# A change to a kernel

A Trainium2 kernel in Tile. Each change is traced through the code before it is run; then its result is given, and at the end why.

## The inputs

From the reference program:

~~~python
D_MODEL = 1024
BATCH = 1
SEQ = 1024
DEPTH = 1
N_GROUPS = 4
GROUP_W = D_MODEL // N_GROUPS
MIX_W = N_GROUPS * GROUP_W
HEADS = 4
HEAD_DIM = GROUP_W // HEADS
Q_BLOCK = 128
EPS = 1e-6
NSA_KV_DIM = HEAD_DIM
CMP_LEN = 32
CMP_STRIDE = 16
CMP_HIDDEN = 256
SLC_BLOCK = 64
SLC_TOPK = 16
WINDOW = 512
N_NSA_BRANCH = 3
DIFF_QK_DIM = HEAD_DIM // 2
DIFF_V_DIM = HEAD_DIM
RET_CHUNK = 128
SSM_HEAD_DIM = HEAD_DIM
SSM_HEADS = GROUP_W // SSM_HEAD_DIM
SSM_GROUPS = 2
SSM_STATE = 128
CONV_W = 4
CONV_CH = GROUP_W + 2 * SSM_GROUPS * SSM_STATE
SSM_CHUNK = 128
N_ALIBI_HEADS = 2 * HEADS
IN_W = sum(w for _, w in IN_LAYOUT)
kernel_name = "hymba_nsa_diff_retnet_ssd_trunk"
_first_inputs = setup_inputs
_narrow_inputs = setup_inputs
~~~

The reference program's inputs, by name, type and shape:

~~~text
x: float32 [1, 1024, 1024]
norm_w: float32 [1, 1024]
w_in: float32 [1, 1024, 3984]
w_out: float32 [1, 1024, 1024]
nsa_pe_k: float32 [1, 32, 64]
nsa_pe_v: float32 [1, 32, 64]
nsa_w_ck1: float32 [1, 2048, 256]
nsa_w_ck2: float32 [1, 256, 64]
nsa_w_cv1: float32 [1, 2048, 256]
nsa_w_cv2: float32 [1, 256, 64]
diff_lam_q1: float32 [1, 32]
diff_lam_k1: float32 [1, 32]
diff_lam_q2: float32 [1, 32]
diff_lam_k2: float32 [1, 32]
diff_subln_w: float32 [1, 64]
ret_gn_w: float32 [1, 256]
ssm_conv_w: float32 [1, 4, 768]
ssm_conv_b: float32 [1, 768]
ssm_dt_bias: float32 [1, 4]
ssm_A_log: float32 [1, 4]
ssm_D: float32 [1, 4]
ssm_norm_w: float32 [1, 256]
final_norm_w: float32 [1024]
~~~

## The kernel

This version passes the check below. Parts that the changes do not touch are left out, as marked.

~~~python
import math
from contextlib import ExitStack
import numpy as np
import concourse.bass as bass
import concourse.tile as tile
from concourse import mybir
from concourse._compat import with_exitstack
F32 = mybir.dt.float32
F32R = mybir.dt.float32r
BF16 = mybir.dt.bfloat16
AF = mybir.ActivationFunctionType
ALU = mybir.AluOpType
AX = mybir.AxisListType.X
PSUM = bass.MemoryType.PSUM
S = 1024
D = 1024
P = 128
NT = S // P
# ... lines 19 to 25 left out
OFF = {}
# ... lines 27 to 31 left out
    OFF[_n] = _o
    _o += _w
def shape_constants():
# ... lines 35 to 52 left out
    ret = np.concatenate([dec.reshape(P, -1), xi.reshape(P, -1), zeta, cd], axis=1)
# ... lines 54 to 65 left out
def merge(*streams):
    live = [[g, float(n), 0] for g, n in streams]
    while live:
        s = min(live, key=lambda e: e[2] / e[1])
        try:
            next(s[0])
            s[2] += 1
        except StopIteration:
            live.remove(s)
def run(g):
    for _ in g:
        pass
def chain(*gens):
    for g in gens:
        yield from g
@with_exitstack
def hybrid_trunk_kernel(ctx: ExitStack, tc: tile.TileContext, a, out, dbg=None):
    nc = tc.nc
    V, A, T, G, SP = nc.vector, nc.scalar, nc.tensor, nc.gpsimd, nc.sync
# ... lines 85 to 95 stand in the diff
    def sb(tag, shape, dt=F32):
        uid[0] += 1
        name = f"{tag}{uid[0]}"
        if tag in rings:
            return rings[tag].tile(shape, dt, name=name, padded_shape=[P] + list(shape[1:]))
        assert slots[tag], tag + " has no free slot"
        s = slots[tag].pop(0)
        t = s.tile(shape, dt, name=name)
        held[t.tensor.name] = (tag, s)
        return t
    def free(*tiles):
        for t in tiles:
            tag, s = held.pop(t.tensor.name)
# ... lines 109 to 115 stand in the diff
    def bc(ap, n):
        return ap[:, :, None].to_broadcast([ap.shape[0], ap.shape[1], n])
    tri = const("tri", [P, 3, P])
    SP.dma_start(tri, a["c_tri"].rearrange("p (a b) -> p a b", a=3))
    ident, tri_le, tri_gt = tri[:, 0, :], tri[:, 1, :], tri[:, 2, :]
# ... lines 121 to 124 left out
    for n, cnt in NVEC:
        vofs[n] = r
        src = a[n][0]
        if len(src.shape) == 1:
            src = src.rearrange("(r c) -> r c", c=P)
        elif src.shape[1] == 64:
            src = src.rearrange("(r two) c -> r (two c)", two=2)
        else:
            src = src.rearrange("w (r c) -> (w r) c", c=P)
# ... lines 134 to 143 left out
        xx = sb("P", [P, D])
# ... lines 145 to 148 left out
    pv = ps("mm", [P, P])
# ... lines 150 to 156 left out
    def rsqrt_mean(dst, ssq, n):
        V.tensor_scalar(dst, ssq, 1.0 / n, EPS, op0=ALU.mult, op1=ALU.add)
        G.tensor_tensor(dst, dst, mhalf[:, :dst.shape[-1]], op=ALU.pow)
    h_hi = [sb("h", [P, S], F32R) for _ in range(NK)]
    h_lo = [sb("h", [P, S], F32R) for _ in range(NK)]
    for u in range(2):
        for t in range(4 * u, 4 * u + 4):
            if u:
# ... lines 165 to 171 stand in the diff
            rsqrt_mean(ss[:, 1:2], ss[:, 0:1], D)
            V.tensor_scalar(xt[t], xt[t], ss[:, 1:2], None, op0=ALU.mult)
        for k in range(NK):
            pt = ps("PT", [P, 512])
            for q in range(4):
                T.transpose(pt[:, q * P:(q + 1) * P], xt[4 * u + q][:, k * P:(k + 1) * P], ident)
            hs = slice(u * 512, u * 512 + 512)
            A.activation(h_hi[k][:, hs], pt, AF.Copy, scale=vcol("norm_w", k))
# ... lines 180 to 186 stand in the diff
    m_causal, m_lower, m_causal_t = mk[:, 0:P], mk[:, P:2 * P], mk[:, 2 * P:3 * P]
    m_cmp = mk[:, 3 * P:].rearrange("p (i n) -> p i n", n=64)
    ident_bf = const("ident_bf", [P, P], BF16)
    V.tensor_copy(ident_bf, ident)
    ones = const("ones", [P, P])
    G.memset(ones, 1.0)
    cret = const("cret", [P, 512 + 256 + 4 + 2])
# ... lines 194 to 197 left out
    def weights(w, cols):
# ... lines 199 to 201 left out
        for k0 in range(0, NK, step):
            raw = sb("wraw", [P, step, c])
            o = 0
            for off, n in cols:
                SP.dma_start(raw[:, :, o:o + n], w[:, k0:k0 + step, off:off + n])
# ... lines 207 to 213 stand in the diff
    def proj_t(cols, evac):
        w = weights(w_in, cols)
        for u in range(2):
            hs = slice(u * 512, u * 512 + 512)
            p = ps("mm", [P, 512])
            for k in range(NK):
                T.matmul(p, w[k][0], h_hi[k][:, hs], start=(k == 0), stop=False)
                T.matmul(p, w[k][1], h_hi[k][:, hs], start=False, stop=False)
                T.matmul(p, w[k][0], h_lo[k][:, hs], start=False, stop=(k == NK - 1))
                if k == 3:
                    yield
            evac(u, p)
            yield
    def proj_n(cols, evac):
        c = sum(n for _, n in cols)
        w = weights(w_in, cols)
        for t in range(NT):
            hs = slice(t * P, (t + 1) * P)
            p = ps("mm", [P, c])
            for k in range(NK):
                T.matmul(p, h_hi[k][:, hs], w[k][0], start=(k == 0), stop=False)
                T.matmul(p, h_hi[k][:, hs], w[k][1], start=False, stop=False)
                T.matmul(p, h_lo[k][:, hs], w[k][0], start=False, stop=(k == NK - 1))
            evac(t, p)
            yield
    def split(hi, lo, src, scale=1.0):
        A.activation(hi, src, AF.Copy, scale=scale)
        if scale == 1.0:
            V.tensor_tensor(lo, src, hi.bitcast(F32), op=ALU.subtract)
        else:
# ... lines 244 to 255 stand in the diff
    for i, n in enumerate(("diff_lam_q1", "diff_lam_k1", "diff_lam_q2", "diff_lam_k2")):
        SP.dma_start(lamt[:, i, :], a[n].to_broadcast([P, 32]))
    lam = const("lam", [P, 4])
    V.tensor_tensor(lamt[:, 0:3:2, :], lamt[:, 0:3:2, :], lamt[:, 1:4:2, :], op=ALU.mult)
    V.tensor_reduce(lam[:, 0:2], lamt[:, 0:3:2, :], axis=AX, op=ALU.add)
    A.activation(lam[:, 0:2], lam[:, 0:2], AF.Exp)
# ... lines 262 to 291 stand in the diff
            yield c0, e
            c0 = e
    def softmax_rows(s, n, nm, den, pt):
        V.tensor_reduce(nm, s[:, :n], axis=AX, op=ALU.max, negate=True)
        A.activation(pt[:, :n], s[:, :n], AF.Exp, bias=nm, scale=1.0, accum_out=den)
    def transposed_pv(o, blocks, first, last):
        done = 0
        i = 0
        while i < len(blocks):
            grp, cols = [], 0
# ... lines 302 to 306 left out
            pt = ps("PT", [P, 512])
# ... lines 308 to 310 left out
            hi, lo = sb("pth", [P, 512], F32R), sb("ptl", [P, 512], F32R)
            split(hi[:kk, :cols], lo[:kk, :cols], pt[:kk, :cols])
            for (vv, pb), c in grp:
                w = len(pb) * P
                oc = slice(pb[0][0], pb[0][0] + w)
                done += 1
                T.matmul(o[:, oc], vv, hi[:kk, c:c + w], start=(first and done == 1), stop=False)
                T.matmul(o[:, oc], vv, lo[:kk, c:c + w], start=False, stop=(last and done == len(blocks)))
            yield
    r0 = const("r0", [P, NT, 4])
# ... lines 321 to 329 stand in the diff
                n = (i + 1) * P
# ... lines 331 to 337 stand in the diff
                    T.matmul(s[:, i * P:n], ident_bf, m_causal, start=False, stop=True)
                    pp = sb("P", [P, S])
                    softmax_rows(s, n, st[:, m:m + 1], st[:, 2 + m:3 + m], pp)
                    pm.append(pp)
                V.tensor_scalar(st[:, 2:4], st[:, 2:4], 1e-30, None, op0=ALU.max)
                V.reciprocal(st[:, 4:6], st[:, 2:4])
                V.tensor_copy(r0[:, i, h:h + 1], st[:, 4:5])
                V.scalar_tensor_tensor(st[:, 6:7], st[:, 5:6], neglam, st[:, 2:3], op0=ALU.mult, op1=ALU.mult)
                V.scalar_tensor_tensor(pm[0][:, :n], pm[1][:, :n], st[:, 6:7], pm[0][:, :n],
                                       op0=ALU.mult, op1=ALU.add)
                pa.append(pm[0])
                yield
            o = ps("O", [P, 256])
# ... lines 351 to 364 stand in the diff
    def diff_finish():
        for t in range(NT):
            p = ps("PT", [P, 256])
            for j in range(2):
                T.transpose(p[:, j * P:(j + 1) * P], y_diff[j][:, t * P:(t + 1) * P], ident)
            y, sq, st = sb("t", [P, 4, 64]), sb("t", [P, 4, 64]), sb("sm", [P, 8])
            V.tensor_tensor(y, p.rearrange("p (h d) -> p h d", h=4), bc(r0[:, t, :], 64), op=ALU.mult)
            G.tensor_tensor(sq, y, y, op=ALU.mult)
            V.tensor_reduce(st[:, 0:4], sq, axis=AX, op=ALU.add)
            rsqrt_mean(st[:, 4:8], st[:, 0:4], 64)
            V.tensor_tensor(y, y, bc(st[:, 4:8], 64), op=ALU.mult)
            SP.dma_start(d_diff[t * P:(t + 1) * P, :].rearrange("p (h d) -> p h d", h=4), y)
            yield
        free(y_diff[0], y_diff[1])
    dtt = const("dtt", [P, 10, 32])
    ex = const("ex", [P, 3, 32])
    hst = const("hst", [P, 2, P])
    dskip = const("dskip", [P, 4])
    cwh = const("cwh", [P, 30])
    def ssd_prep():
        b = const("ssmb", [P, 8])
        SP.dma_start(b[:, 0:4], a["ssm_dt_bias"].to_broadcast([P, 4]))
        SP.dma_start(b[:, 4:8], a["ssm_A_log"].to_broadcast([P, 4]))
        SP.dma_start(dskip, a["ssm_D"].to_broadcast([P, 4]))
        V.tensor_scalar(cwh, vec[:, vofs["ssm_conv_w"]:vofs["ssm_conv_w"] + 30], 0.5, None, op0=ALU.mult)
        A.activation(b[:, 4:8], b[:, 4:8], AF.Exp)
        V.tensor_scalar(b[:, 4:8], b[:, 4:8], -1.0, None, op0=ALU.mult)
        u, w, e, r, s, s2, acc, dt, da, dd = [dtt[:, i, :] for i in range(10)]
        def hb(ap):
            return ap[:, None, :].to_broadcast([P, NT, 4])
        def v3(ap):
            return ap.rearrange("p (c h) -> p c h", h=4)
        V.tensor_tensor(v3(u), dtraw, hb(b[:, 0:4]), op=ALU.add)
        V.scalar_tensor_tensor(w, u, -1.0, u, op0=ALU.mult, op1=ALU.max)
        A.activation(e, w, AF.Exp, scale=-1.0)
        V.tensor_scalar(w, e, 2.0, None, op0=ALU.add)
        V.reciprocal(r, w)
        V.tensor_tensor(s, e, r, op=ALU.mult)
        V.tensor_tensor(s2, s, s, op=ALU.mult)
        V.tensor_scalar(acc, s2, 1.0 / 17, None, op0=ALU.mult)
        for d in (15, 13, 11, 9, 7, 5, 3):
            V.scalar_tensor_tensor(acc, acc, 1.0 / d, s2, op0=ALU.add, op1=ALU.mult)
        V.scalar_tensor_tensor(acc, acc, 1.0, s, op0=ALU.add, op1=ALU.mult)
        V.tensor_scalar(w, u, 0.0, None, op0=ALU.max)
        V.scalar_tensor_tensor(dt, acc, 2.0, w, op0=ALU.mult, op1=ALU.add)
        V.tensor_tensor(v3(da), v3(dt), hb(b[:, 4:8]), op=ALU.mult)
        p = ps("PT", [P, 96])
        T.matmul(p[:, 0:32], tri_le, da, start=True, stop=True)
        T.matmul(p[:, 32:64], tri_gt, da, start=True, stop=True)
        T.matmul(p[:, 64:96], ones, da, start=True, stop=True)
        A.activation(ex, p.rearrange("p (a c) -> p a c", a=3), AF.Exp)
# ... lines 416 to 454 stand in the diff
            xs = sb("t", [P, 2, 2, 64])
            V.tensor_tensor(xs[:, 0], xn, bc(dt[:, hc], 64), op=ALU.mult)
            G.tensor_tensor(xs[:, 1], xn, bc(dd[:, hc], 64), op=ALU.mult)
# ... lines 458 to 461 left out
            p2 = ps("PT", [P, 2, P])
            T.matmul(p2, tri_gt, tr, start=True, stop=False)
            T.matmul(p2, ident_bf, m_causal_t[:, None, :].to_broadcast([P, 2, P]), start=False, stop=True)
            seg = sb("t", [P, 2, P])
# ... lines 466 to 472 stand in the diff
            hv = hst[:, g, :].rearrange("p (h d) -> p h d", h=2)
            V.tensor_tensor(hv, hv, bc(ex[:, 2, hc], 64), op=ALU.mult)
            V.tensor_tensor(hst[:, g, :], hst[:, g, :], p3[:, 256:384], op=ALU.add)
            y = sb("t", [P, 2, 2, 64])
            V.tensor_tensor(y[:, 0], p3[:, 128:256].rearrange("p (h d) -> p h d", h=2), bc(ex[:, 0, hc], 64),
                            op=ALU.mult)
            G.tensor_tensor(y[:, 1], xn, bc(dskip[:, 2 * g:2 * g + 2], 64), op=ALU.mult)
            G.tensor_tensor(y[:, 0], y[:, 0], y[:, 1], op=ALU.add)
# ... lines 481 to 505 stand in the diff
            T.transpose(p1[:, 1, :], k, ident)
            for h in range(2):
                hs = slice(64 * h, 64 * h + 64)
                pw = p1[:, 0, :] if h == 0 else ps("PT", [P, P])
                T.matmul(pw, k[hs, :], q[hs, :], start=True, stop=True)
# ... lines 511 to 517 left out
            p2 = ps("PT", [P, 2, P])
# ... lines 519 to 523 left out
            for h in range(2):
                hs = slice(64 * h, 64 * h + 64)
# ... lines 526 to 528 left out
            st = sb("sm", [P, 8])
            pv = p2[:, 0, :].rearrange("p (h d) -> p h d", h=2)
            V.tensor_reduce(st[:, 0:2], pv, axis=AX, op=ALU.add)
            V.tensor_scalar(st[:, 0:2], st[:, 0:2], 1.0 / 64, None, op0=ALU.mult)
            V.tensor_tensor(o[:, 0], pv, bc(st[:, 0:2], 64), op=ALU.subtract)
            G.tensor_tensor(o[:, 1], o[:, 0], o[:, 0], op=ALU.mult)
            V.tensor_reduce(st[:, 2:4], o[:, 1], axis=AX, op=ALU.add)
            rsqrt_mean(st[:, 4:6], st[:, 2:4], 64)
# ... lines 537 to 559 stand in the diff
        for t in range(4):
            kb = 4 * u + t
            pt = ps("PT", [P, P])
# ... lines 563 to 585 stand in the diff
        A.activation(ev, p, AF.Copy)
# ... lines 587 to 593 stand in the diff
                SP.dma_start(kvs[n][64:128, 0:511], src[:, 1:512])
            else:
                SP.dma_start(kvs[n][64:128, 511:1023], src)
    k1c = const("k1c", [P, 64], F32R)
    k2c = const("k2c", [P, 64], F32R)
    vvc = const("vvc", [64, P], F32R)
# ... lines 600 to 606 stand in the diff
            w1 = a["nsa_w_c%s1" % n][0].rearrange("(j p) c -> p j c", p=P)
            w2 = sb("t", [P, 2, 64])
            SP.dma_start(w2, a["nsa_w_c%s2" % n][0].rearrange("(j p) c -> p j c", p=P))
            for jj in range(16):
                if jj < 8:
                    s = src[:, :, 2 * jj:2 * jj + 1]
                else:
                    s = kvs[n][:, 16:1024].rearrange("p (n l) -> p n l", l=16)[:, :, 2 * jj - 16:2 * jj - 15]
                G.tensor_scalar(blk[:, jj, 0:63], s.rearrange("p n l -> p (n l)"),
                                vec[:, pe + jj:pe + jj + 1], None, op0=ALU.add)
            free(kvs[n])
            yield
            hid = sb("t", [P, 2, 64])
            for half in range(2):
                p = ps("mm", [P, 64])
                for q in range(4):
                    wt = sb("whi" if q % 2 else "wlo", [P, 4, P])
                    SP.dma_start(wt, w1[:, 4 * q:4 * q + 4, half * P:(half + 1) * P])
                    for jj in range(4):
                        T.matmul(p, wt[:, jj, :], blk[:, 4 * q + jj, :], start=(q + jj == 0),
                                 stop=(q == 3 and jj == 3))
                th = sb("t", [P, 2, 64])
                A.activation(th[:, 0, :], p, AF.Tanh, scale=0.5)
                V.tensor_scalar(th[:, 0, :], th[:, 0, :], 0.5, 0.5, op0=ALU.mult, op1=ALU.add)
                V.tensor_tensor(hid[:, half, :], p, th[:, 0, :], op=ALU.mult)
                yield
            free(blk)
            p = ps("mm", [P, 64])
            if n == "k":
                for half in range(2):
                    T.matmul(p[0:64, :], w2[:, half, :], hid[:, half, :], start=(half == 0), stop=(half == 1))
                split(k1c[0:64, :], k2c[0:64, :], p[0:64, :])
                move(k1c[64:128, :], k2c[0:64, :])
                A.activation(k2c[0:64, :], p[0:64, :], AF.Copy)
            else:
                for half in range(2):
                    T.matmul(p[0:64, :], hid[:, half, :], w2[:, half, :], start=(half == 0), stop=(half == 1))
                split(vvc[:, 0:64], vvc[:, 64:128], p[0:64, :])
            yield
    y_nsa = {}
    def gate_prep():
        A.activation(gates, gates, AF.Tanh, scale=0.5)
# ... lines 649 to 661 stand in the diff
                T.matmul(s[:, n, :], q2[h][:, qs], k2c, start=False, stop=(n == 1))
            V.tensor_reduce(st[:, 0:2], s, axis=AX, op=ALU.max, negate=True)
            V.tensor_scalar(st[:, 0:2], st[:, 0:2], 1e30, None, op0=ALU.min)
            pc = sb("t", [P, 2, 64])
            for n in range(2):
                A.activation(pc[:, n, :], s[:, n, :], AF.Exp, bias=st[:, n:n + 1], scale=1.0,
# ... lines 668 to 670 left out
            V.tensor_tensor(st[:, 4:6], st[:, 4:6], gates[:, i, 6 * hp:6 * hp + 6:3], op=ALU.mult)
            V.tensor_tensor(pc, pc, bc(st[:, 4:6], 64), op=ALU.mult)
            yield from transposed_pv(o, [(vvc, [(n * P, pc[:, n, :]) for n in range(2)])], True, False)
            for bi, b in enumerate(("win", "slc")):
                b0 = max(0, i - 4) if b == "win" else 0
                n = (i + 1 - b0) * P
# ... lines 677 to 683 stand in the diff
                        diag = c1 == n
                        T.matmul(s[:, c0:c1], q1[h][:, qs], k1[b][:, kc], start=True, stop=False)
                        T.matmul(s[:, c0:c1], q2[h][:, qs], k2[b][:, kc], start=False, stop=not (lower or diag))
# ... lines 687 to 690 left out
                    pt = sb("P", [P, S])
                    softmax_rows(s, n, st[:, m:m + 1], st[:, 2 + m:3 + m], pt)
                    pp.append(pt)
                V.tensor_scalar(st[:, 2:4], st[:, 2:4], 1e-30, None, op0=ALU.max)
                V.reciprocal(st[:, 4:6], st[:, 2:4])
# ... lines 696 to 702 stand in the diff
                yield from transposed_pv(o, blocks, False, b == "slc")
            tmp = sb("t", [P, P])
            for m in range(2):
                hs = slice(m * 64, m * 64 + 64)
                A.activation(tmp[hs, :], o[64:128, m * P:(m + 1) * P], AF.Copy)
                V.tensor_tensor(y_nsa[hp][hs, qs], o[0:64, m * P:(m + 1) * P], tmp[hs, :], op=ALU.add)
            yield
        for h in (2 * hp, 2 * hp + 1):
            free(q1[h], q2[h])
        if hp == 1:
# ... lines 713 to 725 stand in the diff
        th = sb("t", [P, 256])
        A.activation(th, p, AF.Tanh, scale=0.5)
        V.scalar_tensor_tensor(th, th, 1.0, p, op0=ALU.add, op1=ALU.mult)
        SP.dma_start(d_zs[t * P:(t + 1) * P, :], th)
    mix_hi, mix_lo = {}, {}
    def mix_tiles(ct):
# ... lines 732 to 738 stand in the diff
        mix_tiles(hp)
        for u in range(2):
# ... lines 741 to 747 stand in the diff
        wv = const("wv%d" % base, [P, 2])
        for j in range(2):
            s, f = scal(j)
# ... lines 751 to 760 stand in the diff
                for t in range(4):
                    A.activation(zr[:, t, :], yr[:, t, :], AF.Square, accum_out=st[:, t:t + 1])
                rsqrt_mean(st[:, 4:8], st[:, 0:4], 256)
                V.tensor_tensor(yr, yr, bc(st[:, 4:8], 256), op=ALU.mult)
                free(zr)
            for j in range(2):
                p = ps("PT", [P, 512])
                for t in range(4):
                    T.transpose(p[:, t * P:(t + 1) * P], yr[:, t, j * P:(j + 1) * P], ident)
                if base == 6:
                    A.activation(mix_hi[6 + j][:, us], p, AF.Copy, scale=wv[:, j:j + 1])
                    V.scalar_tensor_tensor(mix_lo[6 + j][:, us], p, wv[:, j:j + 1],
                                           mix_hi[6 + j][:, us].bitcast(F32), op0=ALU.mult, op1=ALU.subtract)
                else:
# ... lines 775 to 786 stand in the diff
        for c in range(4):
            w = weights(w_out, [(c * 256, 256)])
            cs = slice(c * 256, c * 256 + 256)
            for t in range(NT):
                hs = slice(t * P, (t + 1) * P)
                p = ps("mm" if t % 2 else "O", [P, 256])
# ... lines 793 to 798 left out
                A.activation(junk, res[t][:, cs], AF.Square, accum_out=sq[t][:, c:c + 1])
                if c == 3:
                    V.tensor_reduce(sq[t][:, 4:5], sq[t][:, 0:4], axis=AX, op=ALU.add)
                    rsqrt_mean(sq[t][:, 5:6], sq[t][:, 4:5], D)
                    V.scalar_tensor_tensor(res[t], res[t], sq[t][:, 5:6], fw, op0=ALU.mult, op1=ALU.mult)
                    SP.dma_start(out[0, hs, :], res[t])
# ... lines 805 to 842 stand in the diff
    run(mix_rows(2, d_diff, lambda j: (vcol("subln", 0), 0.5 * (1.0 - LAM_INIT))))
    for hp in range(2):
        run(mix_nsa(hp))
    run(out_proj())
# ... lines 847 to 849 left out
def kernel(**inputs):
    import concourse.bacc as bacc
    from concourse.bass_utils import run_bass_kernel_spmd
# ... lines 853 to 855 left out
    given.update(shape_constants())
    for n, v in given.items():
# ... lines 858 to 864 stand in the diff
~~~

## The check

Each version is built for the chip and then run in the instruction-level simulator with its race detector on. The run must end, and the outputs must be finite and agree with the reference within bounds. A version can fail by a data race, a semaphore race, a deadlock, NaN or inf, wrong values, a read of memory that it has not written, or a refusal by the build. The simulator fills memory that was never written with NaN and refuses most reads of bytes that still belong to an earlier tile. Tile gives a tile its slot at its first write; tiles of one tag take their slots in the order in which the code first writes them, while other ready work may be reordered; a deadlock over slots is found when the kernel is built.

## Change 1, to the kernel above

~~~diff
--- before.py
+++ after.py
@@ -85,11 +85,11 @@
     pool = ctx.enter_context(tc.tile_pool(name="sb", bufs=1))
     psum = ctx.enter_context(tc.tile_pool(name="ps", bufs=1, space=PSUM))
     dram = ctx.enter_context(tc.tile_pool(name="dr", bufs=1, space=bass.MemoryType.DRAM))
-    RINGS = dict(wraw=(1, 4352), whi=(2, 4352), wlo=(2, 4352), ev=(3, 2048), P=(5, 4096), pth=(2, 2048),
-                 ptl=(2, 2048), t=(6, 1024), sm=(32, 32))
-    SLOTS = dict(h=16, stk=8, vv=4, m=5)
+    RINGS = dict(wraw=(1, 4352), whi=(2, 4352), wlo=(2, 4352), ev=(4, 2048), P=(6, 4096), pth=(2, 2048),
+                 ptl=(2, 2048), t=(6, 1024), sm=(32, 32), cin=(2, 2080), ch=(4, 1536))
+    SLOTS = dict(h=16, b=13)
     rings = {n: pool.ring(b * sz, name="r_" + n) for n, (b, sz) in RINGS.items()}
-    slots = {n: [pool.ring(4128 if n == "m" else 4096, name=f"s_{n}{i}") for i in range(c)]
+    slots = {n: [pool.ring(4096, name=f"s_{n}{i}") for i in range(c)]
              for n, c in SLOTS.items()}
     held = {}
     uid = [0]
@@ -109,7 +109,7 @@
             slots[tag].append(s)
     def const(name, shape, dt=F32):
         return pool.tile(shape, dt, name=name, tag=name, bufs=1)
-    PSB = dict(S=2, PT=2, O=1, mm=1)
+    PSB = dict(S1=1, S2=1, PT=2, O=1, mm=2)
     def ps(tag, shape):
         uid[0] += 1
         return psum.tile(shape, F32, name=f"{tag}{uid[0]}", tag=tag, bufs=PSB[tag])
@@ -165,7 +165,7 @@
                 xx = sb("P", [P, D])
                 SP.dma_start(xx, x[t * P:(t + 1) * P, :])
                 xt.append(xx)
-            sq = sb("m", [P, D])
+            sq = sb("b", [P, D])
             ss = sb("sm", [P, 2])
             A.activation(sq, xt[t], AF.Square, accum_out=ss[:, 0:1])
             free(sq)
@@ -180,7 +180,7 @@
             V.scalar_tensor_tensor(h_lo[k][:, hs], pt, vcol("norm_w", k), h_hi[k][:, hs].bitcast(F32),
                                    op0=ALU.mult, op1=ALU.subtract)
     mk = const("mk", [P, 3 * P + NT * 64], BF16)
-    mkf = sb("m", [P, 3 * P + NT * 64])
+    mkf = sb("b", [P, 3 * P + NT * 64])
     SP.dma_start(mkf, a["c_masks"])
     G.tensor_scalar(mk, mkf, 1.0, 0.0, op0=ALU.mult, op1=ALU.add)
     free(mkf)
@@ -207,7 +207,7 @@
                 o += n
             hi = sb("whi", [P, step, c], F32R)
             lo = sb("wlo", [P, step, c], F32R)
-            G.tensor_scalar(hi, raw, 1.0, 0.0, op0=ALU.mult, op1=ALU.add)
+            A.activation(hi, raw, AF.Copy)
             G.tensor_tensor(lo, raw, hi.bitcast(F32), op=ALU.subtract)
             parts.append((hi, lo))
         return [(parts[k // step][0][:, k % step, :], parts[k // step][1][:, k % step, :]) for k in range(NK)]
@@ -244,12 +244,14 @@
             V.scalar_tensor_tensor(lo, src, scale, hi.bitcast(F32), op0=ALU.mult, op1=ALU.subtract)
     def move(dst, src):
         SP.dma_start(dst.bitcast(F32), src.bitcast(F32))
-    vvd = [sb("vv", [P, NT, P], F32R) for _ in range(4)]
     gates = const("gates", [P, NT, 12])
     dtraw = const("dtraw", [P, NT, 4])
+    d_vd = dram.tile([P, 4, NT, P], F32R, name="d_vd")
     def evac_n1(t, p):
-        for h in range(4):
-            split(vvd[h][:, t, 0:64], vvd[h][:, t, 64:128], p[:, h * 64:h * 64 + 64])
+        st = sb("ev", [P, 4, P], F32R)
+        pv = p[:, 0:256].rearrange("p (h d) -> p h d", h=4)
+        split(st[:, :, 0:64], st[:, :, 64:128], pv)
+        move(d_vd[:, :, t, :], st)
         V.tensor_copy(gates[:, t, :], p[:, 256:268])
         V.tensor_copy(dtraw[:, t, :], p[:, 268:272])
     lamt = sb("t", [P, 4, 32])
@@ -262,30 +264,35 @@
     V.tensor_tensor(lam[:, 2:3], lam[:, 1:2], lam[:, 0:1], op=ALU.subtract)
     V.tensor_scalar(lam[:, 2:3], lam[:, 2:3], -LAM_INIT, None, op0=ALU.add)
     neglam = lam[:, 2:3]
-    qa, ka = {}, {}
-    def evac_diff(kind, j):
-        store = qa if kind == "q" else ka
-        scale = 32.0 ** -0.5 if kind == "q" else 1.0
+    d_kaug = dram.tile([64, S], F32R, name="d_kaug")
+    d_qaug = dram.tile([8, 64, S], F32R, name="d_qaug")
+    G.dma_start(d_kaug, a["c_kaug"])
+    G.dma_start(d_qaug, a["c_qaug"])
+    qa, ka, vd = {}, {}, {}
+    def stack_store(name, n):
+        return dram.tile([2, n, S], F32R, name=name)
+    d_dq, d_dk, d_nq = (stack_store("d_" + n, 256) for n in ("dq", "dk", "nq"))
+    d_nk = stack_store("d_nk", P)
+    def evac_split(store, j, scale=1.0):
         def f(u, p):
             hi, lo = sb("ev", [P, 512], F32R), sb("ev", [P, 512], F32R)
             split(hi, lo, p, scale)
-            us = slice(u * 512, u * 512 + 512)
-            for m in range(4):
-                h = 2 * j + m // 2
-                if u == 0:
-                    d = sb("stk", [P, S], F32R)
-                    store[h, m % 2] = d
-                    G.dma_start(d[96:128, :], a["c_qaug"][4 + h, 0:32, :] if kind == "q" else a["c_kaug"][0:32, :])
-                d = store[h, m % 2]
-                ms = slice(32 * m, 32 * m + 32)
-                move(d[0:32, us], hi[ms, :])
-                if kind == "q":
-                    move(d[32:64, us], hi[ms, :])
-                    move(d[64:96, us], lo[ms, :])
-                else:
-                    move(d[32:64, us], lo[ms, :])
-                    move(d[64:96, us], hi[ms, :])
+            for i, e in enumerate((hi, lo)):
+                move(store[i, j * P:(j + 1) * P, u * 512:u * 512 + 512], e)
         return f
+    def load_diff(h):
+        vd[h] = sb("b", [P, NT, P], F32R)
+        move(vd[h], d_vd[:, h])
+        for m in range(2):
+            rs = slice(64 * h + 32 * m, 64 * h + 32 * m + 32)
+            q, k = sb("b", [P, S], F32R), sb("b", [P, S], F32R)
+            qa[h, m], ka[h, m] = q, k
+            for i, (a_, b_) in enumerate(((0, 0), (0, 1), (1, 0))):
+                ds_ = slice(32 * i, 32 * i + 32)
+                move(k[ds_, :], d_dk[b_, rs, :])
+                move(q[ds_, :], d_dq[a_, rs, :])
+            move(q[96:128, :], d_qaug[4 + h, 0:32, :])
+            move(k[96:128, :], d_kaug[0:32, :])
     def score_chunks(c0, c1):
         while c0 < c1:
             e = min(c1, (c0 // 512 + 1) * 512)
@@ -321,9 +328,14 @@
     y_diff = {}
     def diff_head(h):
         j, h2 = divmod(h, 2)
+        if h == 0:
+            load_diff(0)
         if h2 == 0:
-            y_diff[j] = sb("m", [P, S])
+            y_diff[j] = sb("b", [P, S])
         for ip in range(4):
+            if ip == 2 and h < 3:
+                need("diff1" if h else "diff0")
+                load_diff(h + 1)
             pair = (2 * ip, 2 * ip + 1)
             pa = []
             for i in pair:
@@ -331,7 +343,7 @@
                 st = sb("sm", [P, 8])
                 pm = []
                 for m in range(2):
-                    s = ps("S", [P, S])
+                    s = ps("S1", [P, 512]) if n <= 512 else ps("S2", [P, S])
                     for c0, c1 in score_chunks(0, n):
                         T.matmul(s[:, c0:c1], qa[h, m][:, i * P:(i + 1) * P], ka[h, m][:, c0:c1],
                                  start=True, stop=(c1 < n))
@@ -351,14 +363,14 @@
             blocks = []
             for kb in range(pair[1] + 1):
                 pb = [(n * P, pa[n][:, kb * P:(kb + 1) * P]) for n in range(2) if kb <= pair[n]]
-                blocks.append((vvd[h][:, kb, :], pb))
+                blocks.append((vd[h][:, kb, :], pb))
             yield from transposed_pv(o, blocks, True, True)
             tmp = sb("t", [P, 256])
             hs = slice(h2 * 64, h2 * 64 + 64)
             A.activation(tmp[hs, :], o[64:128, :], AF.Copy)
             V.tensor_tensor(y_diff[j][hs, ip * 256:(ip + 1) * 256], o[0:64, :], tmp[hs, :], op=ALU.add)
             yield
-        free(qa[h, 0], qa[h, 1], ka[h, 0], ka[h, 1], vvd[h])
+        free(qa[h, 0], qa[h, 1], ka[h, 0], ka[h, 1], vd[h])
     d_diff = dram.tile([S, 256], F32, name="d_diff")
     d_ret = dram.tile([S, 256], F32, name="d_ret")
     d_ssm = dram.tile([S, 256], F32, name="d_ssm")
@@ -416,39 +428,39 @@
         V.tensor_tensor(dd, dt, ex[:, 1, :], op=ALU.mult)
         V.memset(hst, 0.0)
         yield
-    conv_out = {}
+    d_conv = dram.tile([6, P, S], F32, name="d_conv")
     def evac_conv(i):
         st = {}
         def f(u, p):
+            cin = sb("cin", [P, 516])
             if u == 0:
-                st["cin"] = sb("m", [P, 4 + S])
-                conv_out[i] = sb("m", [P, S])
-                V.memset(st["cin"][:, 0:4], 0.0)
-            cin, o = st["cin"], conv_out[i]
-            b = u * 512
-            A.activation(cin[:, 4 + b:4 + b + 512], p, AF.Copy)
-            acc = o[:, b:b + 512]
-            A.activation(acc, cin[:, 4 + b:4 + b + 512], AF.Identity, bias=cwh[:, 24 + i:25 + i],
-                         scale=cwh[:, 18 + i:19 + i])
+                V.memset(cin[:, 0:4], 0.0)
+            else:
+                V.tensor_copy(cin[:, 0:4], st["cin"][:, 512:516])
+            st["cin"] = cin
+            A.activation(cin[:, 4:516], p, AF.Copy)
+            acc = sb("ev", [P, 512])
+            A.activation(acc, cin[:, 4:516], AF.Identity, bias=cwh[:, 24 + i:25 + i], scale=cwh[:, 18 + i:19 + i])
             for w in range(3):
-                V.scalar_tensor_tensor(acc, cin[:, 1 + w + b:1 + w + b + 512], cwh[:, 6 * w + i:6 * w + i + 1],
+                V.scalar_tensor_tensor(acc, cin[:, 1 + w:513 + w], cwh[:, 6 * w + i:6 * w + i + 1],
                                        acc, op0=ALU.mult, op1=ALU.add)
             th = sb("ev", [P, 512])
             A.activation(th, acc, AF.Tanh)
             V.scalar_tensor_tensor(acc, th, 1.0, acc, op0=ALU.add, op1=ALU.mult)
-            if u == 1:
-                free(cin)
+            SP.dma_start(d_conv[i, :, u * 512:u * 512 + 512], acc)
         return f
     def ssd_group(g):
-        xT, bT, cT = conv_out[g], conv_out[2 + g], conv_out[4 + g]
         dt, da, dd = dtt[:, 7, :], dtt[:, 8, :], dtt[:, 9, :]
         for c in range(NT):
             cs = slice(c * P, (c + 1) * P)
             hc = slice(c * 4 + 2 * g, c * 4 + 2 * g + 2)
+            ch = sb("ch", [P, 3, P])
+            SP.dma_start(ch, d_conv[g:6:2, :, cs].rearrange("a p c -> p a c"))
+            xT, bT, cT = ch[:, 0, :], ch[:, 1, :], ch[:, 2, :]
             p1 = ps("PT", [P, 384])
-            T.transpose(p1[:, 0:128], xT[:, cs], ident)
-            T.transpose(p1[:, 128:256], bT[:, cs], ident)
-            T.matmul(p1[:, 256:384], bT[:, cs], cT[:, cs], start=True, stop=True)
+            T.transpose(p1[:, 0:128], xT, ident)
+            T.transpose(p1[:, 128:256], bT, ident)
+            T.matmul(p1[:, 256:384], bT, cT, start=True, stop=True)
             xb = sb("t", [P, 2, P])
             A.activation(xb, p1[:, 0:256].rearrange("p (a c) -> p a c", a=2), AF.Copy)
             xn = xb[:, 0, :].rearrange("p (h d) -> p h d", h=2)
@@ -466,7 +478,7 @@
             A.activation(seg, p2, AF.Exp)
             V.tensor_tensor(seg, p1[:, None, 256:384].to_broadcast([P, 2, P]), seg, op=ALU.mult)
             p3 = ps("PT", [P, 384])
-            T.matmul(p3[:, 128:256], cT[:, cs], hst[:, g, :], start=True, stop=True)
+            T.matmul(p3[:, 128:256], cT, hst[:, g, :], start=True, stop=True)
             T.matmul(p3[:, 256:384], xb[:, 1, :], xs[:, 1], start=True, stop=True)
             for h in range(2):
                 T.matmul(p3[:, h * 64:h * 64 + 64], seg[:, h, :], xs[:, 0, h, :], start=True, stop=True)
@@ -481,25 +493,27 @@
             V.tensor_tensor(y[:, 0], p3[:, 0:128].rearrange("p (h d) -> p h d", h=2), y[:, 0], op=ALU.add)
             SP.dma_start(d_ssm[cs, g * P:(g + 1) * P].rearrange("p (h d) -> p h d", h=2), y[:, 0])
             yield
-        free(xT, bT, cT)
-    rq, rk, rv = {}, {}, {}
-    def evac_copy(store, j):
+    d_rqk = dram.tile([2, 2, P, S], F32, name="d_rqk")
+    d_rv = dram.tile([S, 256], F32, name="d_rv")
+    def evac_rqk(i, j):
         def f(u, p):
-            if u == 0:
-                store[j] = sb("m", [P, S])
-            A.activation(store[j][:, u * 512:u * 512 + 512], p, AF.Copy)
+            e = sb("ev", [P, 512])
+            A.activation(e, p, AF.Copy)
+            SP.dma_start(d_rqk[i, j, :, u * 512:u * 512 + 512], e)
         return f
     def evac_rv(t, p):
-        if t % 4 == 0:
-            rv[t // 4] = sb("m", [P, 4, 256])
-        A.activation(rv[t // 4][:, t % 4, :], p, AF.Copy)
+        e = sb("ev", [P, 256])
+        A.activation(e, p, AF.Copy)
+        SP.dma_start(d_rv[t * P:(t + 1) * P, :], e)
     sbd = const("sbd", [P, P])
     def ret_pair(j):
         V.memset(sbd, 0.0)
         for c in range(NT):
             cs = slice(c * P, (c + 1) * P)
-            q, k = rq[j][:, cs], rk[j][:, cs]
-            v = rv[c // 4][:, c % 4, j * P:(j + 1) * P]
+            ch = sb("ch", [P, 3, P])
+            SP.dma_start(ch[:, 0:2, :], d_rqk[:, j, :, cs].rearrange("a p c -> p a c"))
+            SP.dma_start(ch[:, 2, :], d_rv[cs, j * P:(j + 1) * P])
+            q, k, v = ch[:, 0, :], ch[:, 1, :], ch[:, 2, :]
             v3 = v.rearrange("p (h d) -> p h d", h=2)
             w = sb("t", [P, 2, P])
             p1 = ps("PT", [P, 2, P])
@@ -537,23 +551,15 @@
             V.tensor_tensor(o[:, 0], o[:, 0], bc(st[:, 4:6], 64), op=ALU.mult)
             SP.dma_start(d_ret[cs, j * P:(j + 1) * P].rearrange("p (h d) -> p h d", h=2), o[:, 0])
             yield
-        free(rq[j], rk[j])
-        if j == 1:
-            free(rv[0], rv[1])
     q1, q2, k1, k2 = {}, {}, {}, {}
     vvs = {}
-    def evac_nsa_k(u, p):
-        hi, lo = sb("ev", [P, 512], F32R), sb("ev", [P, 512], F32R)
-        split(hi, lo, p)
-        us = slice(u * 512, u * 512 + 512)
-        for b, n in enumerate(("slc", "win")):
-            if u == 0:
-                k1[n], k2[n] = sb("vv", [P, S], F32R), sb("vv", [P, S], F32R)
-                G.dma_start(k2[n][64:128, :], a["c_kaug"])
-            bs = slice(64 * b, 64 * b + 64)
-            move(k1[n][0:64, us], hi[bs, :])
-            move(k1[n][64:128, us], lo[bs, :])
-            move(k2[n][0:64, us], hi[bs, :])
+    def load_nsa_k(n):
+        bs = slice(64, 128) if n == "win" else slice(0, 64)
+        k1[n], k2[n] = sb("b", [P, S], F32R), sb("b", [P, S], F32R)
+        move(k1[n][0:64, :], d_nk[0, bs, :])
+        move(k1[n][64:128, :], d_nk[1, bs, :])
+        move(k2[n][0:64, :], d_nk[0, bs, :])
+        move(k2[n][64:128, :], d_kaug)
     def evac_nsa_v(u, p):
         vt = sb("ev", [P, 512])
         A.activation(vt, p, AF.Copy)
@@ -563,23 +569,15 @@
             T.transpose(pt, vt[:, t * P:(t + 1) * P], ident)
             for b, n in enumerate(("slc", "win")):
                 if kb == 0:
-                    vvs[n] = sb("m", [P, NT, P], F32R)
+                    vvs[n] = sb("b", [P, NT, P], F32R)
                 split(vvs[n][:, kb, 0:64], vvs[n][:, kb, 64:128], pt[:, b * 64:b * 64 + 64])
-    def evac_nsa_q(j):
-        def f(u, p):
-            hi, lo = sb("ev", [P, 512], F32R), sb("ev", [P, 512], F32R)
-            split(hi, lo, p, 0.125)
-            us = slice(u * 512, u * 512 + 512)
-            for h2 in range(2):
-                h = 2 * j + h2
-                if u == 0:
-                    q1[h], q2[h] = sb("stk", [P, S], F32R), sb("stk", [P, S], F32R)
-                    G.dma_start(q2[h][64:128, :], a["c_qaug"][h])
-                hs = slice(64 * h2, 64 * h2 + 64)
-                move(q1[h][0:64, us], hi[hs, :])
-                move(q1[h][64:128, us], hi[hs, :])
-                move(q2[h][0:64, us], lo[hs, :])
-        return f
+    def load_nsa_q(h):
+        q1[h], q2[h] = sb("b", [P, S], F32R), sb("b", [P, S], F32R)
+        hs = slice(64 * h, 64 * h + 64)
+        move(q1[h][0:64, :], d_nq[0, hs, :])
+        move(q1[h][64:128, :], d_nq[0, hs, :])
+        move(q2[h][0:64, :], d_nq[1, hs, :])
+        move(q2[h][64:128, :], d_qaug[h])
     kvs = {}
     def evac_cmp(u, p):
         ev = sb("ev", [P, 512])
@@ -587,7 +585,7 @@
         b = u * 512
         for i, n in enumerate("kv"):
             if u == 0:
-                kvs[n] = sb("m", [P, S])
+                kvs[n] = sb("b", [P, S])
             src = ev[64 * i:64 * i + 64, :]
             SP.dma_start(kvs[n][0:64, b:b + 512], src)
             if u == 0:
@@ -600,7 +598,7 @@
     def compress():
         G.dma_start(k2c[64:128, :], a["c_kaugc"])
         for n in "kv":
-            blk = sb("m", [P, 16, 64])
+            blk = sb("b", [P, 16, 64])
             V.memset(blk[:, :, 63:64], 0.0)
             src = kvs[n][:, 0:1008].rearrange("p (n l) -> p n l", l=16)
             pe = vofs["nsa_pe_" + n]
@@ -649,13 +647,13 @@
         V.tensor_scalar(gates, gates, 0.5, 0.5, op0=ALU.mult, op1=ALU.add)
         yield
     def nsa_pair(hp):
-        y_nsa[hp] = sb("m", [P, S])
+        y_nsa[hp] = sb("b", [P, S])
         for i in range(NT):
             qs = slice(i * P, (i + 1) * P)
             heads = (2 * hp, 2 * hp + 1)
             o = ps("O", [P, 256])
             st = sb("sm", [P, 8])
-            s = ps("S", [P, 2, 64])
+            s = ps("S1", [P, 2, 64])
             T.matmul(s, ident_bf, m_cmp[:, i:i + 1, :].to_broadcast([P, 2, 64]), start=True, stop=False)
             for n, h in enumerate(heads):
                 T.matmul(s[:, n, :], q1[h][:, qs], k1c, start=False, stop=False)
@@ -677,7 +675,7 @@
                 st = sb("sm", [P, 8])
                 pp = []
                 for m, h in enumerate(heads):
-                    s = ps("S", [P, S])
+                    s = ps("S1", [P, 512]) if n <= 512 else ps("S2", [P, S])
                     for c0, c1 in score_chunks(0, n):
                         kc = slice(b0 * P + c0, b0 * P + c1)
                         lower = b == "win" and i >= 4 and c0 == 0
@@ -696,7 +694,7 @@
                 gi = 6 * hp + (2 if b == "win" else 1)
                 V.tensor_tensor(st[:, 4:6], st[:, 4:6], gates[:, i, gi:gi + 4:3], op=ALU.mult)
                 for m in range(2):
-                    G.tensor_scalar(pp[m][:, :n], pp[m][:, :n], st[:, 4 + m:5 + m], None, op0=ALU.mult)
+                    (G if m else V).tensor_scalar(pp[m][:, :n], pp[m][:, :n], st[:, 4 + m:5 + m], None, op0=ALU.mult)
                 yield
                 blocks = [(vvs[b][:, b0 + kb, :], [(m * P, pp[m][:, kb * P:(kb + 1) * P]) for m in range(2)])
                           for kb in range(n // P)]
@@ -713,13 +711,13 @@
             for b in ("win", "slc"):
                 free(k1[b], k2[b], vvs[b])
     z = {}
+    d_z = dram.tile([6, P, S], F32, name="d_z")
     def evac_z(ct):
         def f(u, p):
-            if u == 0:
-                z[ct] = sb("stk", [P, S])
             th = sb("ev", [P, 512])
             A.activation(th, p, AF.Tanh, scale=0.5)
-            V.scalar_tensor_tensor(z[ct][:, u * 512:u * 512 + 512], th, 1.0, p, op0=ALU.add, op1=ALU.mult)
+            V.scalar_tensor_tensor(th, th, 1.0, p, op0=ALU.add, op1=ALU.mult)
+            SP.dma_start(d_z[ct, :, u * 512:u * 512 + 512], th)
         return f
     d_zs = dram.tile([S, 256], F32, name="d_zs")
     def evac_zs(t, p):
@@ -732,7 +730,8 @@
         mix_hi[ct], mix_lo[ct] = sb("h", [P, S], F32R), sb("h", [P, S], F32R)
     def gated_split(ct, us, src, scal):
         pr = sb("ev", [P, 512])
-        V.scalar_tensor_tensor(pr, src, scal, z[ct][:, us], op0=ALU.mult, op1=ALU.mult)
+        SP.dma_start(pr, d_z[ct, :, us])
+        V.scalar_tensor_tensor(pr, src, scal, pr, op0=ALU.mult, op1=ALU.mult)
         A.activation(mix_hi[ct][:, us], pr, AF.Copy)
         G.tensor_tensor(mix_lo[ct][:, us], pr, mix_hi[ct][:, us].bitcast(F32), op=ALU.subtract)
     def mix_nsa(hp):
@@ -741,7 +740,7 @@
             us = slice(u * 512, u * 512 + 512)
             gated_split(hp, us, y_nsa[hp][:, us], 0.5)
             yield
-        free(y_nsa[hp], z[hp])
+        free(y_nsa[hp])
     def mix_rows(base, src, scal):
         for j in range(2):
             mix_tiles(base + j)
@@ -751,10 +750,10 @@
             V.tensor_scalar(wv[:, j:j + 1], s, f, None, op0=ALU.mult)
         for u in range(2):
             us = slice(u * 512, u * 512 + 512)
-            yr = sb("m", [P, 4, 256])
+            yr = sb("b", [P, 4, 256])
             SP.dma_start(yr, src[us, :].rearrange("(t p) c -> p t c", p=P))
             if base == 6:
-                zr = sb("m", [P, 4, 256])
+                zr = sb("b", [P, 4, 256])
                 SP.dma_start(zr, d_zs[us, :].rearrange("(t p) c -> p t c", p=P))
                 V.scalar_tensor_tensor(yr, yr, 0.5, zr, op0=ALU.mult, op1=ALU.mult)
                 st = sb("sm", [P, 8])
@@ -775,12 +774,10 @@
                     gated_split(base + j, us, p, wv[:, j:j + 1])
                 yield
             free(yr)
-        if base != 6:
-            free(z[base], z[base + 1])
     def out_proj():
-        fw = sb("m", [P, D])
+        fw = sb("b", [P, D])
         SP.dma_start(fw, a["final_norm_w"][None, :].to_broadcast([P, D]))
-        res = [sb("P" if t < 5 else "vv", [P, D]) for t in range(NT)]
+        res = [sb("P" if t < 5 else "b", [P, D]) for t in range(NT)]
         for t in range(NT):
             SP.dma_start(res[t], x[t * P:(t + 1) * P, :])
         sq = [const("osq%d" % t, [P, 8]) for t in range(NT)]
@@ -805,38 +802,72 @@
                 yield
     def cols(name, i=0):
         return [(OFF[name] + i * P, P)]
+    def pt(name, j, evac):
+        return proj_t(cols(name, j), evac)
     run(proj_n([(OFF["diff_v"], 256), (OFF["gate"], 12), (OFF["dt"], 4)], evac_n1))
-    run(proj_t(cols("diff_q"), evac_diff("q", 0)))
-    run(proj_t(cols("diff_k"), evac_diff("k", 0)))
-    def ssm_stream():
-        yield from ssd_prep()
-        for g in range(2):
-            for i in (g, 2 + g, 4 + g):
-                yield from proj_t(cols("xbc", i), evac_conv(i))
-            yield from ssd_group(g)
-    run(chain(diff_head(0), diff_head(1)))
-    run(ssm_stream())
-    run(proj_t(cols("diff_q", 1), evac_diff("q", 1)))
-    run(proj_t(cols("diff_k", 1), evac_diff("k", 1)))
-    run(chain(diff_head(2), diff_head(3)))
-    run(diff_finish())
-    run(proj_n([(OFF["ret_v"], 256)], evac_rv))
-    for j in range(2):
-        run(proj_t(cols("ret_q", j), evac_copy(rq, j)))
-        run(proj_t(cols("ret_k", j), evac_copy(rk, j)))
-        run(ret_pair(j))
-    run(proj_n([(OFF["ssm_z"], 256)], evac_zs))
-    run(proj_t([(OFF["k_cmp"], 128)], evac_cmp))
-    run(compress())
-    run(proj_t([(OFF["k_slc"], 64), (OFF["k_win"], 64)], evac_nsa_k))
-    run(proj_t([(OFF["v_slc"], 64), (OFF["v_win"], 64)], evac_nsa_v))
-    run(gate_prep())
-    for j in range(2):
-        run(proj_t(cols("nsa_q", j), evac_nsa_q(j)))
-        run(nsa_pair(j))
-    for ct, n in ((2, "diff_z"), (4, "ret_z"), (0, "nsa_z")):
+    run(pt("diff_q", 0, evac_split(d_dq, 0, 32.0 ** -0.5)))
+    run(pt("diff_k", 0, evac_split(d_dk, 0)))
+    conv = {i: pt("xbc", i, evac_conv(i)) for i in range(6)}
+    done = set()
+    def projections():
+        yield from conv[0]
+        yield from conv[2]
+        yield from conv[4]
+        done.add("conv0")
+        run(ssd_prep())
+        run(gate_prep())
+        yield from pt("diff_q", 1, evac_split(d_dq, 1, 32.0 ** -0.5))
+        yield from pt("diff_k", 1, evac_split(d_dk, 1))
+        done.add("diff1")
+        yield from conv[1]
+        yield from conv[3]
+        yield from conv[5]
+        done.add("conv1")
+        yield from proj_n([(OFF["ret_v"], 256)], evac_rv)
         for j in range(2):
-            run(proj_t(cols(n, j), evac_z(ct + j)))
+            yield from pt("ret_q", j, evac_rqk(0, j))
+            yield from pt("ret_k", j, evac_rqk(1, j))
+        done.add("ret")
+        yield from proj_t([(OFF["k_cmp"], 128)], evac_cmp)
+        done.add("cmp")
+        yield from proj_t([(OFF["k_slc"], 64), (OFF["k_win"], 64)], evac_split(d_nk, 0))
+        yield from pt("nsa_q", 0, evac_split(d_nq, 0, 0.125))
+        yield from proj_t([(OFF["v_slc"], 64), (OFF["v_win"], 64)], evac_nsa_v)
+        yield from pt("nsa_q", 1, evac_split(d_nq, 1, 0.125))
+        done.add("nsa")
+        yield from proj_n([(OFF["ssm_z"], 256)], evac_zs)
+        for ct, n in ((4, "ret_z"), (2, "diff_z"), (0, "nsa_z")):
+            for j in range(2):
+                yield from pt(n, j, evac_z(ct + j))
+    proj = projections()
+    done.add("diff0")
+    def need(what):
+        while what not in done:
+            next(proj)
+    def consumers():
+        for h in range(4):
+            if h == 2:
+                need("conv0")
+                yield from ssd_group(0)
+            yield from diff_head(h)
+        need("conv1")
+        yield from ssd_group(1)
+        need("ret")
+        yield from ret_pair(0)
+        yield from ret_pair(1)
+        need("cmp")
+        yield from compress()
+        yield from diff_finish()
+        need("nsa")
+        for n in ("win", "slc"):
+            load_nsa_k(n)
+        load_nsa_q(0)
+        load_nsa_q(1)
+        yield from nsa_pair(0)
+    merge((consumers(), 200), (proj, 108))
+    load_nsa_q(2)
+    load_nsa_q(3)
+    run(nsa_pair(1))
     free(*h_hi, *h_lo)
     run(mix_rows(6, d_ssm, lambda j: (vcol("ssm_norm_w", j), 1.0)))
     run(mix_rows(4, d_ret, lambda j: (vcol("ret_gn_w", j), 0.5)))
@@ -858,7 +889,7 @@
         arrays[f"in_{n}_dram"] = v
         aps[n] = nc.dram_tensor(f"in_{n}_dram", v.shape, mybir.dt.from_np(v.dtype), kind="ExternalInput").ap()
     out = nc.dram_tensor("out_0_dram", (1, S, D), F32, kind="ExternalOutput").ap()
-    with tile.TileContext(nc) as tc:
+    with tile.TileContext(nc, schedule_with_timeline_sim=True) as tc:
         hybrid_trunk_kernel(tc, aps, out)
     r = run_bass_kernel_spmd(nc, [arrays], core_ids=[0])
     return r.results[0]["out_0_dram"]
~~~

### Trace

1. Hunks in order.
- Rings: `ev` 3→4, `P` 5→6, new `cin`, `ch`. Slots `stk`, `vv`, `m` become `b=13`.
- PSUM tags become `S1=1,S2=1,PT=2,O=1,mm=2`.
- `sq`, `mkf` move to `b`; the `hi` weight rounding moves to ScalarE.
- `evac_n1`, diff q/k, conv, ret, NSA q/k and z go through DRAM tiles, reloaded by `load_diff`, `load_nsa_k`, `load_nsa_q`, `ch` and `gated_split`.
- Score tiles split into S1/S2; one NSA gating multiply moves to VectorE.
- The driver becomes `merge((consumers(), 200), (proj, 108))`, with `need`. The TileContext gains a scheduling flag.

2. SBUF in bytes. Old rings: 4352+8704+8704+6144+20480+4096+4096+6144+1024 = 63744. Old slots: 65536+32768+16384+20640 = 135328. Sum 199072. New rings: 4352+8704+8704+8192+24576+4096+4096+6144+1024+4160+6144 = 80192. New slots: 65536+53248 = 118784. Sum 198976, which is 96 bytes less. Space closes.

3. PSUM banks: S1 1, S2 2 (1024 fp32), PT 2, O 1, mm 2, in all 8. The Trainium skill's PSUM page gives 8 banks. For `n <= 512` the only chunk stays inside S1's bank. Closes.

4. Does `slots["b"]` run out? At `ip == 2` of head h, five tiles of h, five of h+1 and `y_diff[0]` are held, 11; for h=2 `y_diff[1]` makes 12. In compress: y_diff 2, kvs at most 2, vvs 2, blk 1. In NSA pair 0: k 4, q 4, vvs 2, y 1 = 11. Pair 1 makes 12. At most 12 of 13, so the assert holds.

5. Are the DRAM rows right? Head 1 reads rows 64–127, stored by j=0; heads 2 and 3 read rows from 128, guarded by `need("diff1")`. Key and query terms pair (k0,q0), (k1,q0), (k0,q1), the old hi·hi, lo·hi, hi·lo. `d_conv[g:6:2]` yields g, g+2, g+4, matching xT, bT, cT. The `cin` halo copies old columns 512:516 into 0:4, right for the second half. `d_rqk[:, j]` is q then k. In `load_nsa_k`, slc takes rows 0–63 and win 64–127. Each writer precedes its reader in the traced order through `need`. Closes.

6. Engine legality: GpSimd gets no PSUM operand in the new lines; `A.activation(hi, raw, ...)` reads SBUF; `d_kaug`'s DMA into float32r is issued from GpSimd, where the Trainium skill's DMA page allows a cast. Closes.

7. What do the two merged streams share? Consumers use PT, O, S1, S2, P, t, sm, ch. `proj` uses mm, ev, cin, wraw, whi, wlo, and PT once without a yield inside. `compress` uses `mm` and also `wt = sb("whi" if q % 2 else "wlo", [P, 4, P])`. So compress and a suspended `proj_t` share `mm` and the weight rings. Does compress run while a `proj_t` is suspended?

8. Yields of proj, cumulative: conv0 12, diff 20, conv1 32, ret_v 40, ret 56, cmp 60, k_slc/k_win 64, nsa_q0 68, v 72, nsa_q1 76. Total 108, matching the constant. Consumers: `diff_head` is 8 + (1+2+3+4) + 4 = 22, assuming 512-column groups (the grouping lines are left out); four heads 88, ssd 16, ret 16. Compress thus starts at c=120.

9. `need` steps are not counted by merge. `need("diff1")` is called at c=31, when the counted p is 17; "diff1" is added on call 21, so 4 extra steps. Later needs are already met: ret at c=104 has counted 57, actual 61. At c=120, counted p is 65 (65/108=0.602 ≥ 0.6), actual 69, inside the v projection's u=0. For c=121, 0.605 > 0.602, so proj steps to actual 70: u=0 evacuated, u=1 not begun. Then c=121 runs k half 0, and c=122 (0.610 ≤ 66/108=0.611) runs half 1 with no proj step between. Then proj opens its u=1 `mm` tile.

10. Ring bytes at that point. With c=128 a weight tile is at most 4352 bytes; step 8 gives 4096 for each of W_hi, W_lo of v, still to be read by u=1. Half 0 takes two wlo tiles of 2048, half 1 two more. The `wlo` ring is 8704. If W_lo sits at 0, the wt tiles take 4096 and 6144 and the third falls at 0. If W_lo sits at 4096, they take 0 and 2048 and the third falls at 4096. Either way the third, half 1's q=0, lands on W_lo when the ring is used in order. That the ring runs in order is suggested by its name and by separate hand-freed slots for long-lived tiles; its code is not printed.

11. Could other ready work release W_lo? Its remaining readers are u=1's matmuls into a new `mm` tile. Half 1's `mm` tile comes first in code, so it must be first written first. That first write is `T.matmul(p, wt[:, jj, :], ..., start=...)` with q=0, which needs the third wlo tile. That tile needs W_lo's release, which needs u=1's matmuls, which need their `mm` tile after half 1's. The second `mm` buffer does not break this, since the order of first writes is what binds. The cycle closes under an in-order ring.

12. Sensitivity: had compress's halves met proj at actual 71, the u=1 tile would already be open and W_lo could drain. The count puts them at 70, and 69 would close the cycle too. The old driver ran compress alone, so no weight tile was pending there.

13. Remaining: `O` and `P` belong to consumers only. The `P` ring of 6 holds four probability tiles of a pair with room. `gated_split` reloads z into `pr`, then overwrites it elementwise; Tile orders both. Closes.

14. Weighing: space, rows, engines and slots close. The surviving fault is the cycle across `wlo` and `mm` while compress is interleaved with the v projection. It rests on in-order ring placement and on the yield count. The forecast is a deadlock found when the kernel is built; a ring able to reuse any free bytes would let it pass.

Verdict before the run: it deadlocks (chance of passing: 42 in 100).

### Result

The version deadlocked.

~~~text
DeadlockException: Deadlock detected!
Tile b1307_6615 (needed by I-6619, InstDMACopy from kernel.py::246) is waiting for a slot of tag 's_b0_90_3' of pool 'sb' (bufs=1); live tiles on the bytes of that tag's free slots: b438_2373.
Tile whi907_4563 (needed by I-4564, InstDMACopy from kernel.py::622) is waiting for a slot of tag 'r_whi_64_24' of pool 'sb' (bufs=1); live tiles on the bytes of that tag's free slots: whi877_4414.
Tile whi909_4575 (needed by I-4576, InstDMACopy from kernel.py::622) is waiting for a slot of tag 'r_whi_64_25' of pool 'sb' (bufs=1); live tiles on the bytes of that tag's free slots: whi877_4414.
Tile wlo906_4557 (needed by I-4558, InstDMACopy from kernel.py::622) is waiting for a slot of tag 'r_wlo_65_24' of pool 'sb' (bufs=1); live tiles on the bytes of that tag's free slots: wlo878_4415.
Tile wlo908_4569 (needed by I-4570, InstDMACopy from kernel.py::622) is waiting for a slot of tag 'r_wlo_65_25' of pool 'sb' (bufs=1); live tiles on the bytes of that tag's free slots: wlo878_4415.
Tile wraw967_4873 (needed by I-4874, InstDMACopy from kernel.py::206) is waiting for a slot of tag 'r_wraw_63_23' of pool 'sb' (bufs=1); live tiles on the bytes of that tag's free slots: wraw927_4693.
Tile b1619_7876 (needed by I-7877, InstDMACopy from kernel.py::779) is waiting for a slot of tag 's_b5_95_4' of pool 'sb' (bufs=1); live tiles on the bytes of that tag's free slots: b987_4975.
Tile b1625_7883 (needed by I-7891, InstDMACopy from kernel.py::782) is waiting for a slot of tag 's_b6_96_4' of pool 'sb' (bufs=1); live tiles on the bytes of that tag's free slots: b988_4976.
Tile b991_4987 (needed by I-4989, InstDMACopy from kernel.py::246) is waiting for a slot of tag 's_b12_102_3' of pool 'sb' (bufs=1); live tiles on the bytes of that tag's free slots: b889_4466.
Tile b1309_6621 (needed by I-6625, InstDMACopy from kernel.py::246) is waiting for a slot of tag 's_b2_92_4' of pool 'sb' (bufs=1); live tiles on the bytes of that tag's free slots: b990_4982.
[cut]
~~~

## Trying a fix

Steps 7 to 11 found it: `wlo906`/`wlo908` and `whi907`/`whi909` are half 1's four `wt` tiles, held by `wlo878` and `whi877`, the v projection's weights awaiting `u=1`. A repair can keep `wt` out of rings that a suspended projection holds; `P` belongs to the consumers.

~~~diff
--- before.py
+++ after.py
@@ -619,5 +619,5 @@
                 p = ps("mm", [P, 64])
                 for q in range(4):
-                    wt = sb("whi" if q % 2 else "wlo", [P, 4, P])
+                    wt = sb("P", [P, 4, P])
                     SP.dma_start(wt, w1[:, 4 * q:4 * q + 4, half * P:(half + 1) * P])
                     for jj in range(4):
~~~

The `wt` tiles take 2048 bytes each from the 24576-byte `P` ring, where every earlier tile's last use precedes compress in the code, so half 1's first matmul no longer needs the v projection's release. SBUF and PSUM totals stay the same. `mm` is still shared, but one of its two buffers drains without the suspended projection. The risk is a second fault behind the cut message, in the DRAM reloads or the `b` slots. Chance of passing: 77 in 100.

The patched version read memory that it had not written, or went out of bounds.

~~~text
RuntimeError: Attempt to read data for sbuf tensor cwh_353 (id: 64) accessed memory that's uninitialized
~~~

### A second try, on top of the first

The run shows that the first fault is gone: the build passed and the simulator started, and a fault it had hidden now shows. `cwh`, the halved conv weights and biases, is written only in `ssd_prep`. `evac_conv` reads it as `bias=cwh[:, 24 + i:25 + i]` and as the tap scales. The old `ssm_stream` ran `ssd_prep` before any conv projection. Change 1's `projections` steps through `conv[0]`, `conv[2]` and `conv[4]` and only then calls `run(ssd_prep())`, so three evacuations read bytes that nothing has written. A repair must put the write ahead of `conv[0]`. Moving the whole call restores the old order: its inputs, `dtraw` and `vec` among them, are ready before the merge starts, and `ex`, `hst` and `dskip` stay written before `ssd_group(0)`. `gate_prep` can stay, since its reader comes after `need("nsa")`.

~~~diff
--- before.py
+++ after.py
@@ -811,9 +811,9 @@
     done = set()
     def projections():
+        run(ssd_prep())
         yield from conv[0]
         yield from conv[2]
         yield from conv[4]
         done.add("conv0")
-        run(ssd_prep())
         run(gate_prep())
         yield from pt("diff_q", 1, evac_split(d_dq, 1, 32.0 ** -0.5))
~~~

Every `cwh` read now follows its write in the code, and Tile orders the two. The call yields nothing to the merge, so the step counts and the place of compress stay. It adds one `PT` tile, closed within one step, and no ring bytes. Other tiles and DRAM stores read in the merge or after it appear to be written first: `cin`, `ch`, `kvs`, `d_z`. What stays open is a wrong value or a race later in the run, since the simulator stopped early. Chance of passing: 85 in 100.

The patched version passed the check.

The pass confirms both repairs: `wt` out of the suspended projection's rings, and `ssd_prep` before `conv[0]`. Both cure faults and keep the interleaving; the price is that `wt` now queues in `P`. The first patch, run alone, ended the deadlock; the second was not run without it. The patched version was not run on a chip. That `vec` is written before the merge rests on left-out lines. "three evacuations" is false: the function that `evac_conv` returns runs twice for each of three convs, six calls. "It adds one `PT` tile" is false too: the call only moves.

## Why change 1 failed

Of tiles placed by offset that overlap, Tile keeps the first writes in program order, each waiting for the last use of the tiles written earlier on its bytes; this is settled from the tools' source. A last use that stands later in the code, behind the waiting tile on `mm`, closes a cycle. The `mm` leg is likely, since no printed message names it. The earlier kernel ran `run(compress())` with no projection suspended.

The second fault has its own rule, from the stated check: memory never written must as a rule not be read. Left to itself, in straight code, Tile orders a read only after writes that stand before it in the code. `ssm_stream` used to keep `ssd_prep` in front of the conv projections.

On a chip. The build stops while the instructions are being ordered, so no program exists and nothing reaches a chip.

The trace in hindsight. The forecast was right, and by the real cause. Steps 9 to 11 decided it: actual count 70, half 1's q=0 tile on W_lo, and the order of first writes on `mm`.

The trace missed the second fault. Step 5 is false in "Each writer precedes its reader in the traced order through `need`": `cwh` is written in `ssd_prep`, after `conv[0]`, `conv[2]` and `conv[4]` have read it, and no `need` guards it. Step 14's "The surviving fault is the cycle" therefore counts one fault too few, and its "a ring able to reuse any free bytes would let it pass" is false as well, since that build would have met the unwritten `cwh`.

Step 7 is false where it says `proj` uses "PT once without a yield inside": `evac_nsa_v` takes four PT tiles per call, besides the one in `ssd_prep`. Its list for `proj` also omits `b` (`kvs`, `vvs`) and `t` (`evac_zs`), and its list for the consumers omits `b`, `pth` and `ptl`.

Step 14 names only `wlo`; the `whi` tiles wait in the same way.

Step 8 assumed the left-out grouping lines, and step 10 an in-order ring and 4096-byte weight tiles. The first result supports all three. Step 12's case of count 71 is not run.

To carry over. When generators that once ran alone are interleaved, list every tag both use, and count the yields to see which ring tiles a suspended one still has to read. Then check whether the last use of those bytes needs, through a shared tag or any other dependence, something ordered behind the tile that waits for them; here the shared tag is `mm`. Check the new order for constants too: each tile that a preparation step writes, such as `cwh`, needs its write in front of its first reader.
